# A change to a kernel

A Trainium2 kernel in raw Bass. Each change is traced through the code before it is run; then its result is given, and at the end why.

## The inputs

From the reference program:

~~~python
D_MODEL = 1024
BATCH = 1
SEQ = 256
DEPTH = 2
BRANCH_WIDTH = 512
N_BRANCHES = 3
SWA_Q_HEADS = 8
SWA_KV_HEADS = 2
SWA_GROUP = SWA_Q_HEADS // SWA_KV_HEADS
SWA_HEAD_DIM = BRANCH_WIDTH // SWA_Q_HEADS
WINDOW = 128
N_BUCKETS = 32
MAX_DISTANCE = 128
CONV_CHANNELS = BRANCH_WIDTH
CONV_WIDTH = 31
MLA_HEADS = 8
MLA_Q_RANK = 256
MLA_KV_RANK = 128
MLA_NOPE_DIM = 64
MLA_ROPE_DIM = 32
MLA_V_DIM = BRANCH_WIDTH // MLA_HEADS
ROPE_THETA = 10000.0
Q_BLOCK = 128
D_FF = 4 * D_MODEL
EPS = 1e-6
NEG_INF = -1e30
IN_SPLIT_SIZES = (
    SWA_Q_HEADS * SWA_HEAD_DIM,
    SWA_KV_HEADS * SWA_HEAD_DIM,
    SWA_KV_HEADS * SWA_HEAD_DIM,
    2 * CONV_CHANNELS,
    MLA_Q_RANK,
    MLA_KV_RANK,
    MLA_ROPE_DIM,
    N_BRANCHES * D_MODEL,
)
IN_COLS = sum(IN_SPLIT_SIZES)
IN_SPLIT_POINTS = tuple(sum(IN_SPLIT_SIZES[: i + 1]) for i in range(len(IN_SPLIT_SIZES) - 1))
GRID_W = 64
CTX_LEN = 256
RET_HEADS = 4
RET_DK = 128
RET_DV = 128
RET_CHUNK = 128
NA_HEADS = 8
def setup_inputs(seed=0):
    out = dict(first_inputs(seed))
    for name, value in second_inputs(seed + 1).items():
        if name != "x":
            out[name + "_2"] = value
    return out
def setup_inputs(seed=0):
    import zlib
    import numpy as np
    out = dict(_drawn_inputs(seed))
    spreads = {}
    factors = {'swa_sinks': 7.705,
     'g_q_norm': 8.0,
     'g_kv_norm': 4.817,
     'b_dw': 2.871,
     'b_conv_ln': 5.753,
     'ctx_2': 3.421,
     'b_mod_2': 5.042,
     'ab_log_decay_2': 28.64,
     'ab_rpb_2': 64.0,
     'pool_scale_2': 5.812,
     'moe_b_r1_2': 40.706,
     'moe_b_r2_2': 46.406}
    for name, (base, spread) in spreads.items():
        noise = np.random.default_rng([zlib.crc32(name.encode()), seed]).standard_normal(out[name].shape)
        drawn = base * np.exp(spread * noise) if base else spread * noise
        out[name] = jnp.asarray(drawn.astype(out[name].dtype))
    for name, factor in factors.items():
        out[name] = (out[name] * factor).astype(out[name].dtype)
    return out
~~~

## The kernel

This version passes the check below. Parts that the changes do not touch are left out, as marked.

~~~python
from contextlib import ExitStack
import numpy as np
import concourse.bass as bass
from concourse import mybir
F32 = mybir.dt.float32
F32R = mybir.dt.float32r
I32 = mybir.dt.int32
ALU = mybir.AluOpType
ACT = mybir.ActivationFunctionType
AX = mybir.AxisListType
P = 128
T = 256
# ... lines 13 to 26 left out
EXPERTS, GROUPS, PER_GROUP = 32, 4, 8
RET = 4
GRID = 64
POOL_SIZES = (2, 4, 8, 16)
CW = 4096
RING = 4
# ... lines 33 to 35 left out
GATE_UNITS = {u: 12 + i for i, u in enumerate((0, 1, 2, 3, 4, 6, 8, 10, 12, 14))}
MOD_UNITS = {u: i for i, u in enumerate((1, 3, 5, 7, 9, 11, 13, 15, 16, 17))}
# ... lines 38 to 46 left out
PLACE = {what: n for n, what in enumerate(layer_order())}
LAYER_CHUNKS = len(PLACE)
C_AB = LAYERS * LAYER_CHUNKS
C_ABOUT = C_AB + AB_CHUNKS
C_POOL = C_ABOUT + 2
N_CHUNKS = C_POOL + 1
EXPERT_CHUNKS = 3
GROUP_OF = 4
# ... lines 55 to 60 stand in the diff
    return chunk_of(layer, "in", pair // 2)
def chunk_mlp(layer):
    return chunk_of(layer, "mlp")
BRANCH_ORDER = (0, 2, 1)
def columns(spec):
    at, out = 0, {}
    for name, n in spec:
        out[name] = (at, at + n)
        at += n
    return out, at
# ... lines 71 to 76 left out
CONST, N_CONST = columns([
    ("ident", P), ("ones", P), ("mask_cur", P), ("mask_prev", P), ("lower", P),
    ("swap64", P), ("before", P), ("slot_no", SLOTS), ("full", MAX_ROUNDS), ("na_mask", GRID), ("rope_freq", 1), ("rope_sign", 1), ("sum4", 2), ("left_f", 2), ("left_b", 2),
# ... lines 80 to 89 left out
def shape_constants():
# ... lines 91 to 100 left out
    put("before", p[:, None] < p[None, :])
    put("slot_no", np.arange(SLOTS)[None, :])
    put("full", SLOTS * np.arange(MAX_ROUNDS)[None, :])
# ... lines 104 to 130 left out
    cos, sin = np.cos(ang).T, np.sin(ang).T
    put2("axial_cos", np.concatenate([cos, cos]))
    put2("axial_sin", np.concatenate([-sin, sin]))
    counts = np.zeros((P, 4, T), np.float32)
    for g, w in enumerate(POOL_SIZES):
# ... lines 136 to 141 stand in the diff
        self.sems, self.count, self.at = {}, {}, {}
        self.engine, self.owner = None, {}
    def sem(self, kind):
        if kind not in self.sems:
            self.sems[kind] = self.stack.enter_context(self.nc.semaphore(kind))
        return self.sems[kind]
    def give(self, ins, kind, *key):
        assert self.owner.setdefault(kind, self.engine) == self.engine, f"{kind}: one engine raises a semaphore"
        self.count[kind] = self.count.get(kind, 0) + 1
        if key:
            self.at[(kind, *key)] = (kind, self.count[kind])
        ins.then_inc(self.sem(kind), 1)
        return self.count[kind]
    def note(self, event, kind, value):
        self.at[event] = (kind, value)
    def of(self, *event):
        if self.counted:
            return self.counted[event]
        return self.at.get(event, ("not_counted_yet", 1))
    def wait(self, eng, *event):
        kind, value = self.of(*event)
        eng.wait_ge(self.sem(kind), value)
    def base(self, kind, value=None):
# ... lines 165 to 167 left out
def two_blocks_kernel(nc, stream, experts, tokens, ctx_tokens, params, consts, consts2, pool_counts, positions,
                      na_bias, out, counted):
    stack = ExitStack()
    with stack:
        def sb(name, shape, dt=F32):
            return stack.enter_context(nc.sbuf_tensor(name, shape, dt))
        S = Signals(nc, stack, counted)
        shared = {"ring": [P, RING, CW], "h": [P, KT, T], "scratch": [P, KT, T], "arena": [P, 14464], "smax": [P, 6, 512]}
        with ExitStack() as first_names:
            whole = {n: first_names.enter_context(nc.sbuf_tensor(n, v, F32)) for n, v in shared.items()}
        split = {n: sb(f"{n}_split", v, F32R) for n, v in shared.items()}
        ring = whole["ring"]
        x = sb("x", [P, KT, T])
        h = whole["h"]
        scratch = whole["scratch"]
        wide = sb("wide", [P, 8192])
        arena = whole["arena"]
        smax = whole["smax"]
        stat = sb("stat", [P, 2, 512])
        small = sb("small", [P, 384])
# ... lines 188 to 190 left out
        banks = [stack.enter_context(nc.psum_tensor(f"bank{i}", [P, 512], F32)) for i in range(4)]
# ... lines 192 to 195 left out
        def cst(name, i=0, n=None):
            a, b = CONST[name]
            return con[:, a + i:(b if n is None else a + i + n)]
        ident, ones = cst("ident"), cst("ones")
        def carve(tensor, spec):
            at, views = 0, {}
            for name, *dims in spec:
                n = int(np.prod(dims))
                v = tensor[:, at:at + n]
                if len(dims) > 1:
                    v = v.rearrange("p (a b) -> p a b", a=dims[0])
                views[name] = v
                at += n
            return views
        A = carve(arena, [("qa", 4, T), ("ka", T), ("va", 2, P), ("cq", 2, T), ("ckv", T), ("qn", 4, T),
# ... lines 211 to 214 left out
        HI = carve(split["arena"], [("up", 2, CW // 2), ("down", 2, CW // 2)])
        B = carve(arena, [("rq", 4, T), ("rk", 4, T), ("rv", 2, 512), ("nq", 4, T), ("nk", 4, T),
                          ("nv", 2, 512), ("rg", 4, T), ("rkc", 2, 512), ("rvc", 2, 512), ("nkc", 4, T),
                          ("nvc", 2, 512), ("yn", 4, T), ("con2", N_CONST2)])
        PL = carve(arena, [("pad", 1, T + 16), ("lvl", 2, T + 16), ("z", KT, T), ("counts", 4, T)])
        gates = wide[:, 0:24 * T].rearrange("p (a b) -> p a b", a=24)
# ... lines 221 to 227 stand in the diff
        rounds_i = sb("rounds", [P, 2], I32)
        hid = smax
        def flat2(v):
            return v.rearrange("p a b -> p (a b)")
        def rounds_of(eng, i):
            S.wait(eng, "rounds", i)
            return eng.value_load(rounds_i[0:1, 0:1], min_val=1, max_val=MAX_ROUNDS)
# ... lines 235 to 242 left out
        def bank_of(*fill):
            kind_bank = S.of("bank", *fill)
            return banks[kind_bank[1] % 4]
        def open_bank(pe, *fill):
            b = fills["n"] % 4
            last = fills["free"][b]
            if last is not None:
                S.wait(pe, "read", *last)
# ... lines 251 to 253 left out
            return banks[b]
# ... lines 255 to 262 left out
        def _(sp):
            S.engine = "sync"
            def load_chunk(n, frees=None):
                if n >= RING:
                    S.wait(sp, "chunk_used", n - RING)
                if n == C_POOL:
# ... lines 269 to 286 stand in the diff
                more = sp.value_load(rounds_i[0:1, 1:2], min_val=0, max_val=MAX_ROUNDS - 1)
                with sp.If(more > 0):
                    with sp.Fori(0, more) as rnd:
                        with sp.Fori(0, TURNS) as g:
                            turn(rnd * TURNS + g + TURNS, g)
            sp.dma_start(con[:, :], consts).then_inc(S.sem("consts_landed"), 16)
            sp.dma_start(x[:, :, :], tokens).then_inc(S.sem("tokens_landed"), 16)
            sp.dma_start(par[:, :], params).then_inc(S.sem("params_landed"), 16)
            n = 0
            while n < N_CHUNKS:
                mlp = [l for l in range(LAYERS) if n == chunk_mlp(l) + RING]
                if n == C_POOL:
                    load_experts(0)
                if mlp:
                    kind, done = S.of("mlp_done_base", mlp[0])
                    with sp.Fori(0, MLP_CHUNKS // 4 - 1) as i:
                        for j in range(4):
                            sp.wait_ge(S.sem("mlp_chunk_done"), i * 4 + (done + j + 1))
                            src = stream[bass.ds(i * 4 + (n + j), 1), :, :].rearrange("a p c -> p (a c)")
                            sp.dma_start(ring[:, (n + j) % RING, :], src)\
                              .then_inc(S.sem(f"slot_landed{(n + j) % RING}"), 16)
                    n += MLP_CHUNKS - RING
# ... lines 309 to 312 left out
            S.wait(sp, "x_normed", "post", 1, 1)
            sp.dma_start(out, x[:, :, :]).then_inc(S.sem("stored"), 16)
            sp.wait_ge(S.sem("stored"), 16)
        @block.gpsimd
        def _(pool):
            S.engine = "gpsimd"
# ... lines 319 to 327 stand in the diff
            S.wait(pool, "x_normed", "final")
            pool.dma_start(scratch[:, :, :], ctx_tokens).then_inc(S.sem("ctx_landed"), 16)
            S.wait(pool, "x_normed", "post", 0, 0)
            pool.dma_start(PL["counts"], pool_counts.rearrange("p (a b) -> p a b", a=4))\
# ... lines 332 to 334 left out
        def _(pe):
            S.engine = "tensor"
            def chunk(n):
                pe.wait_ge(S.sem(f"slot_landed{n % RING}"), 16 * (n // RING + 1))
                return ring[:, n % RING, :]
            def used_with(n, kind, value):
                S.note(("chunk_used", n), kind, value)
            def product(dst, terms, first=True):
                for i, (a, b) in enumerate(terms):
                    mm = pe.matmul(dst, a, b, start=(first and i == 0), stop=(i == len(terms) - 1))
                return mm
            def over_features(src, tiles, *fill, halves=1, squares_of=None):
                bank = open_bank(pe, *fill)
                if squares_of:
                    for k in range(0, tiles[0], 2):
                        S.wait(pe, "squares", *squares_of, k // 2)
                        for q in range(k, k + 2):
                            mm = pe.matmul(bank[:, 0:T], ones, src(0, q), start=(q == 0), stop=(q == tiles[0] - 1))
                    filled(mm, *fill)
                    return
                for j in range(halves):
                    mm = product(bank[:, j * T:(j + 1) * T], [(ones, src(j, k)) for k in range(tiles[j])])
                filled(mm, *fill)
            def rms_sum(tag):
                over_features(lambda j, k: scratch[:, k, :], [KT], "sum", *tag, squares_of=tag)
            def transposed(dst, src):
                return pe.transpose(dst, src, ident)
            def column_pair(src, n, col, *fill):
                w = chunk(n).rearrange("p (k c) -> p k c", k=KT)
                bank = open_bank(pe, *fill)
                for j in range(2):
                    c = (col + j) * P
                    mm = product(bank[:, j * T:(j + 1) * T], [(w[:, k, c:c + P], src[:, k, :]) for k in range(KT)])
                filled(mm, *fill)
            pe.wait_ge(S.sem("consts_landed"), 16)
            def in_pair(l, pair):
# ... lines 371 to 373 left out
                for j in range(2):
                    c = ((pair % 2) * 2 + j) * P
                    if pair == 2 and j == 1:
                        for t in range(2):
                            mm = product(bank[:, T + t * P:T + (t + 1) * P],
                                         [(h[:, k, t * P:(t + 1) * P], w[:, k, c:c + P]) for k in range(KT)])
                    elif not (pair == 4 and j == 1):
                        mm = product(bank[:, j * T:(j + 1) * T], [(w[:, k, c:c + P], h[:, k, :]) for k in range(KT)])
                filled(mm, "in", l, pair)
                used_with(n, *S.at[("filled", "in", l, pair)])
            def latent_up(l):
# ... lines 385 to 390 left out
                for i in range(2):
                    bank = open_bank(pe, "qn", l, i)
                    for j in range(2):
                        c = (2 * i + j) * P
                        mm = product(bank[:, j * T:(j + 1) * T], [(wq[:, k, c:c + P], cq[:, k, :]) for k in range(2)])
# ... lines 396 to 432 left out
            def turn(l, u):
                S.wait(pe, "probs", l, u)
                bank = open_bank(pe, "t", l, u)
                for i in range(3):
                    mm = transposed(bank[:, i * P:(i + 1) * P], smax[:, u % 4, i * P:(i + 1) * P])
                filled(mm, "t", l, u)
# ... lines 439 to 462 left out
            def to_model(src, chunk_at, wait_for, *fill):
# ... lines 464 to 488 left out
            def mlp(l):
# ... lines 490 to 511 left out
                def down(i, j):
                    slot = (n0 + j) % RING
                    pe.wait_ge(S.sem("mlp_low"), i * 8 + (lb + 2 * j + 2))
                    pe.wait_ge(S.sem("mlp_hidden"), i * 4 + (rb + j + 1))
                    lo = split["ring"][:, slot, 2048:4096].rearrange("p (f c) -> p f c", f=2)
                    hi = HI["down"][:, j % 2, :].rearrange("p (f c) -> p f c", f=2)
                    for f in range(2):
                        v = slice(f * T, (f + 1) * T)
                        for m in range(KT):
                            c = slice(m * P, (m + 1) * P)
                            mm = three(sums[m // 2][:, (m % 2) * T:(m % 2 + 1) * T], hi[:, f, c], lo[:, f, c],
                                       split["smax"][:, 2 + j % 2, v], split["smax"][:, 4 + j % 2, v], False, False)
                    mm.then_inc(S.sem("mlp_chunk_done"), 1)
# ... lines 525 to 658 left out
            for i in range(2):
                bank = open_bank(pe, "ret", i)
                for j in range(2):
# ... lines 662 to 666 left out
                    at = smax[:, 2 + hd, :]
# ... lines 668 to 671 left out
            for what, src in (("sum", lambda hd: B["rkc"].rearrange("p a (b t) -> p (a b) t", b=2)[:, hd, :]),
                              ("sum2", lambda hd: scratch[:, hd, :])):
                for i in range(2):
# ... lines 675 to 679 left out
                    for j in range(2):
                        mm = product(bank[:, j * T:(j + 1) * T], [(ones, src(2 * i + j))])
                    filled(mm, what, "head", i)
            def na_scores(u):
# ... lines 684 to 690 left out
                product(bank[:, 0:T], [(q, B["nk"][a:a + HD, hd // 2, :])])
                mm = product(bank[:, T:2 * T], [(q, B["nkc"][a:a + HD, hd // 2, :])])
# ... lines 693 to 699 left out
            def na_weigh(u):
# ... lines 701 to 704 left out
                mm = product(sums[u // 4][a:a + HD, t * P:(t + 1) * P],
# ... lines 706 to 718 left out
            to_model(lambda k: (B["rg"] if k < 4 else B["yn"])[:, k % 4, :], lambda half: C_ABOUT + half,
                     [("ret_ready", 0), ("y_ready", "na")], "ab_out")
            def layer_norm_sums(i, s):
                S.wait(pe, "added", i, s)
                over_features(lambda j, k: x[:, k, :], [KT], "sum", "post", i, s)
                over_features(lambda j, k: scratch[:, k, :], [KT], "sum2", "post", i, s, squares_of=("post", i, s))
            def moe(i):
                S.wait(pe, "h_ready", "mod", i, 1)
                bank = open_bank(pe, "router", i)
                for t in range(2):
                    mm = product(bank[:, t * 64:t * 64 + 36],
                                 [(h[:, k, t * P:(t + 1) * P], prm("w_router", (i * KT + k) * 36, 36)) for k in range(KT)])
                filled(mm, "router", i)
                for t in range(2):
                    for half in range(2):
                        bank = open_bank(pe, "rows", i, t, half)
                        for k in range(4):
                            mm = transposed(bank[:, k * P:(k + 1) * P], h[:, 4 * half + k, t * P:(t + 1) * P])
                        filled(mm, "rows", i, t, half)
                zero_sums("x_added", 1, "mlp") if i == 0 else zero_sums("added", 0, 1)
                S.wait(pe, "members", i)
                bank = open_bank(pe, "rank", i)
                product(bank[:, 0:32], [(cst("before"), member[:, 0, :])])
                product(bank[:, 32:64], [(ones, member[:, 0, :]), (cst("before"), member[:, 1, :])])
                filled(product(bank[:, 64:96], [(ones, member[:, 0, :]), (ones, member[:, 1, :])]), "rank", i)
                S.wait(pe, "rows_kept", i, 1, 1)
                banks_free()
                def raised(kind, it, add, per_turn):
                    pe.wait_ge(S.sem(f"moe{i}_{kind}"), it * per_turn + add)
# ... lines 748 to 765 stand in the diff
                        w = landed(it, 3 * e + c).rearrange("p (k c) -> p k c", k=4)
                        for kk in range(4):
# ... lines 768 to 810 stand in the diff
                fills["n"] = 0
                fills["free"] = [None] * 4
            layer_norm_sums(0, 0)
            moe(0)
            layer_norm_sums(0, 1)
            w = chunk(C_POOL)[:, 0:2048].rearrange("p (g k c) -> p g k c", g=4, k=2)
            for g in range(4):
                S.wait(pe, "pooled", g)
                bank = open_bank(pe, "pool", g)
                for j in range(2):
                    mm = product(bank[:, j * T:(j + 1) * T],
                                 [(w[:, g, k, j * P:(j + 1) * P], PL["z"][:, 2 * g + k, :]) for k in range(2)])
                filled(mm, "pool", g)
            used_with(C_POOL, *S.at[("filled", "pool", 3)])
            layer_norm_sums(1, 0)
            moe(1)
            layer_norm_sums(1, 1)
        @block.scalar
        def _(act):
# ... lines 830 to 835 left out
            def copy_out(dst, src, kind, key, fill, scale=None):
                bank = take(act, *fill)
                ins = act.activation(dst, src(bank), ACT.Copy, scale=1.0 if scale is None else scale)
                read(kind, S.give(ins, kind, *key), *fill)
            def first_steps():
# ... lines 841 to 848 left out
                act.activation(A["sin"], scratch[:, 0, :], ACT.Sin)
                S.give(act.activation(A["cos"], scratch[:, 1, :], ACT.Sin, bias=float(np.pi / 2)), "rope_tables", 0)
            def copy_mod(l, c):
# ... lines 852 to 857 left out
                S.give(act.activation(A["mod_rows"][:, c % 2, :], bank[:, :], ACT.Copy), "mod_copied", l, c)
# ... lines 859 to 871 left out
            def turned(l, u, n):
# ... lines 873 to 875 left out
                ins = act.activation(smax[:, 4 + u % 2, 0:n], bank[:, 0:n], ACT.Copy)
# ... lines 877 to 887 left out
            def block_1(l):
# ... lines 889 to 951 left out
                def high(i, j, part):
                    slot = (n0 + j) % RING
                    act.wait_ge(S.sem(f"slot_landed{slot}"), i * 16 + 16 * ((n0 + j) // RING + 1))
# ... lines 955 to 957 left out
                    act.activation(HI[("up", "down")[part]][:, j % 2, :], ring[:, slot, 2048 * part:2048 * part + 2048],
                                   ACT.Copy).then_inc(S.sem("mlp_high"), 1)
                def step(i, last=False):
                    for j in range(4):
# ... lines 962 to 966 left out
                        act.activation(hid[:, j % 2, :], banks[j][:, :], ACT.Relu).then_inc(S.sem("relued"), 1)
# ... lines 968 to 993 left out
            for d, name in enumerate(("dec_f", "dec_b")):
# ... lines 995 to 998 left out
            for d, name in enumerate(("left_f", "left_b")):
                for hd in range(RET):
                    ins = act.activation(small[:, 96 + 2 * (4 * d + hd):98 + 2 * (4 * d + hd)], cst(name), ACT.Exp,
# ... lines 1002 to 1031 left out
            for u in range(16 + 3):
# ... lines 1033 to 1038 left out
                if 2 <= u < 18:
                    turned("na", u - 2, 512)
                if u >= 3 and (u - 3) % 4 == 3:
                    pair = (u - 3) // 4
                    S.wait(act, "filled", "y", "na", pair)
                    ins = act.activation(B["yn"][:, pair, :], sums[pair][:, 0:T], ACT.Copy)
                    if pair == 3:
                        S.give(ins, "y_ready", "na")
            def moe(i):
                for t in range(2):
                    for half in range(2):
                        copy_out(M["by_token"][:, t, 512 * half:512 * half + 512], lambda b: b[:, :], "rows_kept",
                                 (i, t, half), ("rows", i, t, half))
                S.wait(act, "router_shifted", i)
                S.give(act.activation(small[:, 0:8], small[:, 0:8], ACT.Exp), "router_exps", i)
                S.wait(act, "top_shifted", i)
                S.give(act.activation(small[:, 8:10], small[:, 8:10], ACT.Exp), "top_exps", i)
# ... lines 1056 to 1070 stand in the diff
            root(("post", 1, 0))
            moe(1)
            root(("post", 1, 1))
        @block.vector
        def _(dve):
# ... lines 1076 to 1086 left out
            def squares(src, tag, tiles=KT):
                for k in range(0, tiles, 2):
                    v = flat(src[:, k:k + 2, :])
                    S.give(dve.tensor_tensor(flat(scratch[:, k:k + 2, :]), v, v, ALU.mult), "squares", *tag, k // 2)
# ... lines 1091 to 1110 left out
            def first_steps():
# ... lines 1112 to 1115 left out
                turns = scratch[:, 3, :]
                link(dve.tensor_copy(A["pk"], pos_i[:, 0:T]))
                link(dve.tensor_scalar(scratch[:, 0, :], A["pk"], cst("rope_freq"), None, ALU.mult))
                link(dve.tensor_scalar(turns, scratch[:, 0, :], float(1 / (2 * np.pi)), 12582912.0, ALU.mult, ALU.add))
                link(dve.tensor_scalar(turns, turns, -12582912.0, None, ALU.add))
                c1 = 6.28125
                link(dve.scalar_tensor_tensor(out=scratch[:, 0, :], in0=turns, scalar=-c1, in1=scratch[:, 0, :],
                                              op0=ALU.mult, op1=ALU.add))
                link(dve.scalar_tensor_tensor(out=scratch[:, 0, :], in0=turns, scalar=-float(2 * np.pi - c1),
                                              in1=scratch[:, 0, :], op0=ALU.mult, op1=ALU.add))
                link(dve.tensor_scalar(scratch[:, 0, :], scratch[:, 0, :], 3.1415925, -3.1415925, ALU.min, ALU.max))
                link(dve.tensor_scalar(scratch[:, 1, :], scratch[:, 0, :], -1.0, None, ALU.mult))
                give_link(dve.tensor_tensor(scratch[:, 1, :], scratch[:, 0, :], scratch[:, 1, :], ALU.min), "angles", 0)
                S.wait(dve, "rope_tables", 0)
                link(dve.tensor_scalar(A["sin"], A["sin"], cst("rope_sign"), None, ALU.mult))
                S.wait(dve, "decay_ln", 0)
                link(dve.tensor_scalar(one_minus, small[:, 32:40], -1.0, 1.0, ALU.mult, ALU.add))
                link(dve.tensor_scalar(equal, one_minus, 0.0, None, ALU.is_equal))
# ... lines 1134 to 1176 left out
            def conv_taps(l, n):
                i = conv_at.setdefault(l, 0)
                for i in range(i, min(i + n, TAPS * CT)):
                    tap, j = i // CT, i % CT
                    acc = A["conv"][:, j, :]
                    src = A["u"][:, j, tap:tap + T]
# ... lines 1183 to 1359 left out
                    ins = dve.tensor_tensor(flat(split["scratch"][:, 2 * i:2 * i + 2, :]), v,
                                            flat(split["h"][:, 2 * i:2 * i + 2, :]).bitcast(F32), ALU.subtract)
# ... lines 1362 to 1372 left out
                    dve.tensor_tensor(split["ring"][:, slot, 2048 * part:2048 * part + 2048], v,
                                      HI[("up", "down")[part]][:, j % 2, :].bitcast(F32), ALU.subtract)\
# ... lines 1375 to 1434 left out
            for which in ("rk", "rq"):
                for i in range(2):
                    bank = take(dve, "swap", which, i)
                    src = B[which][:, 2 * i:2 * i + 2, :]
# ... lines 1439 to 1465 left out
            for hd in range(RET):
                bank = take(dve, "att", hd)
                at = smax[:, 2 + hd, :]
# ... lines 1469 to 1550 left out
            def one_hot(dst, vals, top, rank, tmp, tmp1, n):
# ... lines 1552 to 1555 left out
                link(dve.tensor_tensor(dst, tmp, tmp1.unsqueeze(2).to_broadcast([P, 2, n]), ALU.is_equal))
            def route(i):
# ... lines 1558 to 1573 left out
                one_hot(oh4, g, m4, cst("rank4").rearrange("p (a b) -> p a b", a=2), tmp4, c4, GROUPS)
                S.give(dve.tensor_tensor(small[:, 0:8].rearrange("p (a b) -> p a b", a=2), g,
                                         m4.unsqueeze(2).to_broadcast([P, 2, 4]), ALU.subtract), "router_shifted", i)
                for t in range(2):
                    ins = dve.tensor_tensor(prod[:, t], lg[:, t, 4:36].rearrange("p (g e) -> p g e", g=4),
                                            oh4[:, t].unsqueeze(2).to_broadcast([P, 4, 8]), ALU.mult)
                link(ins)
                link(dve.tensor_reduce(le, prod.rearrange("p t g e -> p t e g"), AX.X, ALU.add))
                rank8 = cst("rank8").rearrange("p (a b) -> p a b", a=2)
# ... lines 1583 to 1588 left out
                for t in range(2):
                    ins = dve.tensor_tensor(member[:, t, :].rearrange(by_group, g=4),
                                            tmp8[:, t].unsqueeze(1).to_broadcast([P, 4, 8]),
                                            oh4[:, t].unsqueeze(2).to_broadcast([P, 4, 8]), ALU.mult)
# ... lines 1593 to 1600 left out
                link(dve.tensor_tensor(oh1, oh1, w1.unsqueeze(2).to_broadcast([P, 2, 8]), ALU.mult))
                link(dve.tensor_tensor(oh2, oh2, w2.unsqueeze(2).to_broadcast([P, 2, 8]), ALU.mult))
                link(dve.tensor_tensor(oh1, oh1, oh2, ALU.add))
                for t in range(2):
                    ins = dve.tensor_tensor(weight_of[:, t, :].rearrange(by_group, g=4),
                                            oh1[:, t].unsqueeze(1).to_broadcast([P, 4, 8]),
                                            oh4[:, t].unsqueeze(2).to_broadcast([P, 4, 8]), ALU.mult)
                link(ins)
                bank = take(dve, "rank", i)
                dve.scalar_tensor_tensor(out=flat2(rank), in0=bank[:, 0:64], scalar=1.0, in1=flat2(member),
# ... lines 1611 to 1613 left out
                read("dve_read", n, "rank", i)
                dve.wait_ge(S.sem("dve_read"), n)
                link(dve.tensor_scalar(flat2(rank), flat2(rank), -1.0, None, ALU.add))
                link(dve.tensor_scalar(small[:, 16:16 + MAX_ROUNDS], cst("full"), fullest, None, ALU.is_lt))
                link(dve.tensor_reduce(more[:, 0:1], small[:, 16:16 + MAX_ROUNDS], AX.X, ALU.add))
                link(dve.tensor_scalar(more[:, 0:1], more[:, 0:1], 1.0, None, ALU.max))
                link(dve.tensor_scalar(more[:, 1:2], more[:, 0:1], -1.0, None, ALU.add))
                give_link(dve.tensor_copy(rounds_i[:, :], more), "rounds", i)
            def moe(i):
# ... lines 1623 to 1650 stand in the diff
                S.wait(dve, "moe_summed", i)
                residual(i, 1, 5, lambda b: (sums[b], None), None)
                post_norm(i, 1)
            moe(0)
            give_link(modulate(h, x, 1, 0, 1), "h_ready", "mod", 1, 0)
# ... lines 1656 to 1658 left out
            for k in range(KT):
                g = k // 2
                link(dve.tensor_copy(pad[:, 8:8 + T], h[:, k, :]))
                cur, at, left, right = pad, 8, 1, 0
                lo, hi = 0, T + 16
                for level in range(g + 1):
                    half = POOL_SIZES[level] // 2
                    left, right = (1, 0) if level == 0 else (half // 2, half // 2)
# ... lines 1667 to 1683 left out
            moe(1)
# ... lines 1685 to 1690 left out
def pack_weights(a):
    out = np.zeros((N_CHUNKS, P, CW), np.float32)
    def put(n, v, at=0):
        v = v.reshape(P, -1)
        out[n, :, at:at + v.shape[1]] = v
    r = np.arange
    for l in range(LAYERS):
# ... lines 1698 to 1707 left out
        for i, cols in enumerate(tiles):
# ... lines 1709 to 1725 left out
        for half in range(2):
            put(chunk_of(l, "out", half), w[:, :, 512 * half:512 * half + 512])
        up, down = by_partition(a["w_up"][l]), by_partition(a["w_down"][l])
# ... lines 1729 to 1737 left out
    for c, at in enumerate(order):
        put(C_AB + c, w[:, :, at:at + 512])
    w = by_partition(a["ab_w_out_2"][0])
    for half in range(2):
# ... lines 1742 to 1773 left out
def pack_neighbour_bias(rpb):
    out = np.zeros((P, HEADS, 6, GRID), np.float32)
    for p in range(P):
        half, qc = p // GRID, p % GRID
# ... lines 1778 to 1798 left out
    ins = {}
    for name, (shape, dtype) in shapes.items():
        ins[name] = nc.dram_tensor(f"in_{name}", shape, mybir.dt.from_np(dtype), kind="ExternalInput").ap()
# ... lines 1802 to 1809 left out
    for _ in range(2):
        nc = bacc.Bacc("TRN2", target_bir_lowering=False, num_devices=1)
        ins, out = program(nc, shapes)
# ... lines 1813 to 1816 left out
~~~

## The check

Each version is built for the chip and then run in the instruction-level simulator with its race detector on. The run must end, and the outputs must be finite and agree with the reference within bounds. A version can fail by a data race, a semaphore race, a deadlock, NaN or inf, wrong values, a read of memory that it has not written, or a refusal by the build. The simulator fills memory that was never written with NaN and refuses most reads of bytes that still belong to an earlier tile.

## Change 1, to the kernel above

~~~diff
--- before.py
+++ after.py
@@ -55,6 +55,7 @@
 TURNS = EXPERTS // GROUP_OF
 SLOTS = 64
 MAX_ROUNDS = T // SLOTS
+EXPERT_RING = 6
 def chunk_of(layer, what, n=0):
     return LAYER_CHUNKS * layer + PLACE[what, n]
 def chunk_in(layer, pair):
@@ -136,6 +137,7 @@
         lo, hi = np.clip(t - w // 2, 0, T), np.clip(t + w - w // 2, 0, T)
         counts[:, g] = 1.0 / (hi - lo)
     return c, c2, counts.reshape(P, 4 * T)
+FREED_BY = ("half_done", "up_done", "down_done")
 class Signals:
     def __init__(self, nc, stack, counted):
         self.nc, self.stack, self.counted = nc, stack, counted
@@ -221,7 +223,13 @@
         wbias = wide[:, 24 * T:32 * T].rearrange("p (h a b) -> p h a b", h=HEADS, a=2)
         W2 = carve(wide, [("nbias", HEADS, 6 * GRID), ("decay", RET, 384), ("qd", 8, T), ("state", 8, P)])
         M = carve(wide, [("by_token", 2, D), ("gathered", KT, GROUP_OF * SLOTS), ("place", 2, GROUP_OF * SLOTS),
-                         ("weighted", 2, GROUP_OF * 2 * SLOTS), ("turned", 512), ("y", 512), ("silu", T), ("hidden", T)])
+                         ("weighted", 2, GROUP_OF * 2 * SLOTS), ("turned", 2, 512), ("y", 512), ("silu", T), ("hidden", T)])
+        M2 = carve(scratch.rearrange("p a b -> p (a b)"),
+                   [("place", 2, GROUP_OF * SLOTS), ("weighted", 2, GROUP_OF * 2 * SLOTS)])
+        gathered = [M["gathered"], h]
+        placed_at = [M["place"], M2["place"]]
+        weighted_at = [M["weighted"], M2["weighted"]]
+        expert_slots = [ring[:, 0, :], ring[:, 1, :], ring[:, 2, :], arena[:, 4096:8192], arena[:, 8192:12288], ring[:, 3, :]]
         weight_of = smax[:, 0, 0:64].rearrange("p (t e) -> p t e", t=2)
         member = smax[:, 0, 64:128].rearrange("p (t e) -> p t e", t=2)
         rank = smax[:, 0, 128:192].rearrange("p (t e) -> p t e", t=2)
@@ -269,18 +277,20 @@
                     S.wait(sp, "moe_summed", 0)
                 sp.dma_start(ring[:, n % RING, :], stream[n]).then_inc(S.sem(f"slot_landed{n % RING}"), 16)
             def load_experts(i):
-                S.wait(sp, "chunk_used", C_POOL - 1 if i == 0 else C_POOL)
-                def turn(it, turn_no):
+                def turn(it, turn_no, first=False):
                     for q in range(EXPERT_CHUNKS * GROUP_OF):
                         e, t = q // EXPERT_CHUNKS, q % EXPERT_CHUNKS
-                        if t == 0:
-                            sp.wait_ge(S.sem(f"moe{i}_down_done"), it * 4 + (e + 1))
-                        else:
-                            sp.wait_ge(S.sem(f"moe{i}_up_done"), it * 4 + (e + 2))
+                        if first and i and q == EXPERT_RING - 1:
+                            S.wait(sp, "chunk_used", C_POOL)
+                        if not first or e >= 2:
+                            sp.wait_ge(S.sem(f"moe{i}_{FREED_BY[t]}"), it * 4 + (e - 1))
                         n = i * EXPERTS * EXPERT_CHUNKS + q
                         src = experts[bass.ds(turn_no * 12 + n, 1), :, :].rearrange("a p c -> p (a c)")
-                        sp.dma_start(ring[:, q % RING, :], src).then_inc(S.sem(f"moe{i}_landed{q % RING}"), 16)
-                turn(0, 0)
+                        sp.dma_start(expert_slots[q % EXPERT_RING], src)\
+                          .then_inc(S.sem(f"moe{i}_landed{q % EXPERT_RING}"), 16)
+                if i == 0:
+                    S.wait(sp, "chunk_used", C_POOL - 1)
+                turn(0, 0, first=True)
                 with sp.Fori(1, TURNS) as g:
                     turn(g, g)
                 S.wait(sp, "rounds", i)
@@ -319,9 +329,6 @@
             pool.dma_start(pos_i[:, :], positions).then_inc(S.sem("positions_landed"), 16)
             S.give(pool.memset(cond[:, :, :], 0.0), "cond_zeroed", 0)
             S.give(pool.memset(A["u"][:, :, 0:30], 0.0), "pad_zeroed", "conv")
-            for i in range(2):
-                for j, kind in enumerate(("down_done", "down_done", "up_done", "up_done")):
-                    pool.memset(small[:, 120 + 4 * i + j:121 + 4 * i + j], 0.0).then_inc(S.sem(f"moe{i}_{kind}"), 1)
             S.wait(pool, "x_added", 1, "mlp")
             pool.dma_start(B["con2"], consts2).then_inc(S.sem("consts2_landed"), 16)
             pool.dma_start(W2["nbias"], na_bias).then_inc(S.sem("na_bias_landed"), 16)
@@ -748,18 +755,15 @@
                 def give(ins, kind):
                     ins.then_inc(S.sem(f"moe{i}_{kind}"), 1)
                 def landed(it, q):
-                    raised(f"landed{q % RING}", it, 16 * (q // RING + 1), 48)
-                    return ring[:, q % RING, :]
-                def gather(it):
-                    raised("placed", it, 1, 1)
-                    for j in range(4):
-                        bank = banks[3 - j]
-                        for a in range(2):
-                            k = 2 * j + a
-                            mm = product(bank[:, a * T:(a + 1) * T],
-                                         [(M["by_token"][:, t, k * P:(k + 1) * P], M["place"][:, t, :]) for t in range(2)])
-                        give(mm, "gather_done")
-                def gate_up(it, e):
+                    raised(f"landed{q % EXPERT_RING}", it, 16 * (q // EXPERT_RING + 1), 32)
+                    return expert_slots[q % EXPERT_RING]
+                def gather(buf, j, bank):
+                    for a in range(2):
+                        k = 2 * j + a
+                        mm = product(bank[:, a * T:(a + 1) * T],
+                                     [(M["by_token"][:, t, k * P:(k + 1) * P], placed_at[buf][:, t, :]) for t in range(2)])
+                    give(mm, "gather_done")
+                def gate_up(it, e, buf):
                     if e == 0:
                         raised("gather_kept", it, 4, 4)
                     for c in range(2):
@@ -768,43 +772,55 @@
                             k = 4 * c + kk
                             for half in range(2):
                                 mm = pe.matmul(banks[0][64 * half:64 * half + 64, :],
-                                               M["gathered"][:, k, e * SLOTS:(e + 1) * SLOTS],
+                                               gathered[buf][:, k, e * SLOTS:(e + 1) * SLOTS],
                                                w[:, kk, 512 * half:512 * half + 512], start=(k == 0), stop=(k == KT - 1))
-                    give(mm, "up_done")
-                def turn(it, e):
+                        give(mm, FREED_BY[c])
+                def turn(it, e, buf):
                     raised("hidden", it, e + 1, 4)
                     for j in range(2):
                         transposed(banks[1][:, j * P:(j + 1) * P], M["hidden"][:, j * P:(j + 1) * P])
                     for t in range(2):
                         mm = transposed(banks[1][:, T + t * P:T + (t + 1) * P],
-                                        M["weighted"][:, t, 2 * e * SLOTS:2 * (e + 1) * SLOTS])
+                                        weighted_at[buf][:, t, 2 * e * SLOTS:2 * (e + 1) * SLOTS])
                     give(mm, "turn_done")
                 def down(it, e):
                     raised("turned", it, e + 1, 4)
                     w = landed(it, 3 * e + 2).rearrange("p (k c) -> p k c", k=4)
                     for k in range(4):
-                        hT = M["turned"][:, (k % 2) * P + (k // 2) * 64:(k % 2) * P + (k // 2) * 64 + 64]
+                        at = (k % 2) * P + (k // 2) * 64
                         for half in range(2):
-                            mm = pe.matmul(banks[2][64 * half:64 * half + 64, :], hT, w[:, k, 512 * half:512 * half + 512],
-                                           start=(k == 0), stop=(k == 3))
+                            mm = pe.matmul(banks[2][64 * half:64 * half + 64, :], M["turned"][:, e % 2, at:at + 64],
+                                           w[:, k, 512 * half:512 * half + 512], start=(k == 0), stop=(k == 3))
                     give(mm, "down_done")
-                def spread(it, e):
-                    raised("y_kept", it, e + 1, 4)
+                def spread(before):
                     for m in (0, 4, 1, 5, 2, 6, 3, 7):
                         a, c = 64 * (m // 4), (m % 4) * P
                         pe.matmul(sums[m // 2][:, (m % 2) * T:(m % 2 + 1) * T], M["y"][a:a + 64, c:c + P],
-                                  M["turned"][a:a + 64, T:2 * T], start=False, stop=False, skip_group_check=True)
-                with pe.Fori(0, rounds_of(pe, i)) as rnd:
-                    with pe.Fori(0, TURNS) as g:
-                        it = rnd * TURNS + g
-                        gather(it)
-                        for e in range(GROUP_OF):
-                            gate_up(it, e)
-                            if e:
-                                spread(it, e - 1)
-                            turn(it, e)
-                            down(it, e)
-                        spread(it, GROUP_OF - 1)
+                                  M["turned"][a:a + 64, before, T:2 * T], start=False, stop=False, skip_group_check=True)
+                def experts_of(it, buf, last=False):
+                    for e in range(GROUP_OF):
+                        gate_up(it, e, buf)
+                        if not last:
+                            if e == 0:
+                                raised("placed", it, 2, 1)
+                            raised("gather_kept", it, 4 + e, 4)
+                            gather(1 - buf, e, banks[3])
+                        turn(it, e, buf)
+                        raised("y_kept", it, e + 1, 4)
+                        spread((e + 1) % 2)
+                        down(it, e)
+                rounds = rounds_of(pe, i)
+                with pe.Fori(0, rounds) as rnd:
+                    raised("placed", rnd, 1, TURNS)
+                    for j in range(4):
+                        gather(0, j, banks[3 - j])
+                    with pe.Fori(0, TURNS // 2 - 1) as g:
+                        for b in range(2):
+                            experts_of(rnd * TURNS + g * 2 + b, b)
+                    experts_of(rnd * TURNS + (TURNS - 2), 0)
+                    experts_of(rnd * TURNS + (TURNS - 1), 1, last=True)
+                pe.wait_ge(S.sem(f"moe{i}_y_kept"), rounds * EXPERTS + 1)
+                spread(1)
                 for b in range(4):
                     mm = pe.matmul(sums[b][:, :], S_zero, con[:, 0:512], start=False, stop=True, skip_group_check=True)
                 S.give(mm, "moe_summed", i)
@@ -1056,15 +1072,12 @@
                 with act.Fori(0, rounds_of(act, i)) as rnd:
                     with act.Fori(0, TURNS) as g:
                         it = rnd * TURNS + g
-                        for j in range(4):
-                            act.wait_ge(S.sem(f"moe{i}_gather_done"), it * 4 + (j + 1))
-                            act.activation(flat2(M["gathered"][:, 2 * j:2 * j + 2, :]), banks[3 - j][:, :], ACT.Copy)\
-                               .then_inc(S.sem(f"moe{i}_gather_kept"), 1)
                         for e in range(GROUP_OF):
-                            act.wait_ge(S.sem(f"moe{i}_up_done"), it * 4 + (e + 3))
+                            act.wait_ge(S.sem(f"moe{i}_up_done"), it * 4 + (e + 1))
                             act.activation(M["silu"], banks[0][:, 0:T], ACT.Silu).then_inc(S.sem(f"moe{i}_silued"), 1)
                             act.wait_ge(S.sem(f"moe{i}_turn_done"), it * 4 + (e + 1))
-                            act.activation(M["turned"], banks[1][:, :], ACT.Copy).then_inc(S.sem(f"moe{i}_turned"), 1)
+                            act.activation(M["turned"][:, e % 2, :], banks[1][:, :], ACT.Copy)\
+                               .then_inc(S.sem(f"moe{i}_turned"), 1)
             root(("post", 0, 0))
             moe(0)
             root(("post", 0, 1))
@@ -1623,28 +1636,46 @@
                 give_link(modulate(h, x, i, 3, 4), "h_ready", "mod", i, 1)
                 scale_x()
                 route(i)
+                def place(it, g, buf):
+                    four = [P, GROUP_OF, SLOTS]
+                    for t in range(2):
+                        ranks = rank[:, t, bass.ds(g * 4, 4)].unsqueeze(2).to_broadcast(four)
+                        ins = dve.tensor_tensor(placed_at[buf][:, t, :].rearrange("p (e s) -> p e s", e=GROUP_OF),
+                                                cst("slot_no").unsqueeze(1).to_broadcast(four), ranks, ALU.is_equal)
+                    ins.then_inc(S.sem(f"moe{i}_placed"), 1)
+                    dve.wait_ge(S.sem(f"moe{i}_placed"), it + 1)
+                    twice = [P, GROUP_OF, 2, SLOTS]
+                    for t in range(2):
+                        w = weight_of[:, t, bass.ds(g * 4, 4)].unsqueeze(2).unsqueeze(3).to_broadcast(twice)
+                        at = placed_at[buf][:, t, :].rearrange("p (e s) -> p e s", e=GROUP_OF).unsqueeze(2)
+                        ins = dve.tensor_tensor(weighted_at[buf][:, t, :].rearrange("p (e a s) -> p e a s", e=GROUP_OF, a=2),
+                                                at.to_broadcast(twice), w, ALU.mult)
+                def keep_gathered(it, j, buf, bank):
+                    dve.wait_ge(S.sem(f"moe{i}_gather_done"), it * 4 + (j + 1))
+                    dve.tensor_copy(flat2(gathered[buf][:, 2 * j:2 * j + 2, :]), bank[:, :])\
+                       .then_inc(S.sem(f"moe{i}_gather_kept"), 1)
+                def experts_of(it, g, buf, last=False):
+                    if not last:
+                        place(it + 1, g + 1, 1 - buf)
+                    for e in range(GROUP_OF):
+                        dve.wait_ge(S.sem(f"moe{i}_silued"), it * 4 + (e + 1))
+                        dve.tensor_tensor(M["hidden"], banks[0][:, T:2 * T], M["silu"], ALU.mult)\
+                           .then_inc(S.sem(f"moe{i}_hidden"), 1)
+                        if not last:
+                            keep_gathered(it + 1, e, 1 - buf, banks[3])
+                        dve.wait_ge(S.sem(f"moe{i}_down_done"), it * 4 + (e + 1))
+                        dve.tensor_copy(M["y"], banks[2][:, :]).then_inc(S.sem(f"moe{i}_y_kept"), 1)
+                dve.memset(M["turned"][:, 1, :], 0.0)
+                dve.memset(M["y"], 0.0).then_inc(S.sem(f"moe{i}_y_kept"), 1)
                 with dve.Fori(0, rounds_of(dve, i)) as rnd:
-                    with dve.Fori(0, TURNS) as g:
-                        it = rnd * TURNS + g
-                        four = [P, GROUP_OF, SLOTS]
-                        for t in range(2):
-                            ranks = rank[:, t, bass.ds(g * 4, 4)].unsqueeze(2).to_broadcast(four)
-                            ins = dve.tensor_tensor(M["place"][:, t, :].rearrange("p (e s) -> p e s", e=GROUP_OF),
-                                                    cst("slot_no").unsqueeze(1).to_broadcast(four), ranks, ALU.is_equal)
-                        ins.then_inc(S.sem(f"moe{i}_placed"), 1)
-                        dve.wait_ge(S.sem(f"moe{i}_placed"), it + 1)
-                        twice = [P, GROUP_OF, 2, SLOTS]
-                        for t in range(2):
-                            w = weight_of[:, t, bass.ds(g * 4, 4)].unsqueeze(2).unsqueeze(3).to_broadcast(twice)
-                            place = M["place"][:, t, :].rearrange("p (e s) -> p e s", e=GROUP_OF).unsqueeze(2)
-                            dve.tensor_tensor(M["weighted"][:, t, :].rearrange("p (e a s) -> p e a s", e=GROUP_OF, a=2),
-                                              place.to_broadcast(twice), w, ALU.mult)
-                        for e in range(GROUP_OF):
-                            dve.wait_ge(S.sem(f"moe{i}_silued"), it * 4 + (e + 1))
-                            dve.tensor_tensor(M["hidden"], banks[0][:, T:2 * T], M["silu"], ALU.mult)\
-                               .then_inc(S.sem(f"moe{i}_hidden"), 1)
-                            dve.wait_ge(S.sem(f"moe{i}_down_done"), it * 4 + (e + 3))
-                            dve.tensor_copy(M["y"], banks[2][:, :]).then_inc(S.sem(f"moe{i}_y_kept"), 1)
+                    place(rnd * TURNS, 0, 0)
+                    for j in range(4):
+                        keep_gathered(rnd * TURNS, j, 0, banks[3 - j])
+                    with dve.Fori(0, TURNS // 2 - 1) as g:
+                        for b in range(2):
+                            experts_of(rnd * TURNS + g * 2 + b, g * 2 + b, b)
+                    experts_of(rnd * TURNS + (TURNS - 2), TURNS - 2, 0)
+                    experts_of(rnd * TURNS + (TURNS - 1), TURNS - 1, 1, last=True)
                     dve.tensor_scalar(flat2(rank), flat2(rank), -float(SLOTS), None, ALU.add)\
                        .then_inc(S.sem(f"moe{i}_ranks_left"), 1)
                     dve.wait_ge(S.sem(f"moe{i}_ranks_left"), rnd + 1)
~~~

### Trace

1. Hunks in order.
- `EXPERT_RING = 6`.
- `FREED_BY`: new semaphore `moe{i}_half_done`.
- Carving: `turned` doubled; `M2` in `scratch`; `gathered[1] = h`; `expert_slots` = ring 0, 1, 2, `arena[:, 4096:8192]`, `arena[:, 8192:12288]`, ring 3.
- Sync `load_experts`: six slots, new waits, the `C_POOL` wait moved to q = 5.
- GpSimd: the pre-increments of `down_done` and `up_done` removed.
- PE: `landed`, `gather(buf, j, bank)`, buffers by parity.
- PE: `half_done`/`up_done` given per c, `spread(before)`, pipelined loop, banks 0 to 3.
- ScalarE: gather copy removed, `up_done` wait now e + 1, `turned[e % 2]`.
- VectorE: `place`, `keep_gathered`, two memsets, one seeding `y_kept`.

2. Space. With D = 1024, `M` needs 2048 + 2048 + 512 + 1024 + 1024 + 512 + 256 + 256 = 7680 of 8192 columns. `M2` needs 1536 of 2048. Arena slots end at 12288 of 14464. `h` is [P, 8, 256] like `M["gathered"]`. Everything fits.

3. Slot reuse. Chunk q = 3e + t takes slot q % 6, last held by expert e − 2, part t, global number 4·it + e − 2. Its release is count 4·it + e − 1, which is the wait. it = 0, e = 2 waits 1; it = 1, e = 0 waits 3; it = 7, e = 3 waits 30. PE gives `half_done` after c = 0, `up_done` after c = 1, `down_done` after `down`, each once per expert. Each slot lands twice a turn, 32, matching `16 * (q // 6 + 1)` with 32 per turn. A slot's second DMA waits for the PE's use of the first, so no two are in flight on one semaphore. The counts agree.

4. First loads for i = 0. `S.wait(sp, "chunk_used", C_POOL - 1)` precedes them. That chunk is the second half of `ab_out`, whose matmuls read `B["rg"]` (arena 6144:7168) and `B["yn"]` (11264:12288). The Trainium skill, TensorE: Matmul & The Clock Gate, states that matmuls start and end in program order, so the PE's arena reads are complete, assuming the event is noted on the last such matmul; those lines (464 to 488) are left out.

5. First loads for i = 1. The old line `S.wait(sp, "chunk_used", C_POOL ...)` now stands only before q = 5. Which slot does the pool chunk hold? `C_POOL % RING` depends on `LAYER_CHUNKS` and `AB_CHUNKS`, which are left out; the code assumes 3. `load_chunk(C_POOL)` waits `moe_summed` 0 on the sync queue, so q = 0 to 4 follow every PE read of moe 0. Do arena slots hit the pool buffers? `PL` ends at 272 + 544 + 2048 + 1024 = 3888, below 4096. `con2` begins at 12288, after slot 4. No overlap is printed; the views `B` below 12288 belong to work before moe 0.

6. Gather pipeline. Per turn `gather_done` and `gather_kept` rise by 4. Round start: PE waits `placed` ≥ 8·rnd + 1, fills banks 3, 2, 1, 0; VectorE copies each after `gather_done` ≥ 4·it + j + 1. `gate_up` e = 0 waits `gather_kept` ≥ 4·it + 4 before writing bank 0, and `turn` later writes bank 1. In the steady state, bank 3 is rewritten after `gather_kept` ≥ 4·it + 4 + e: it = 0, e = 1 needs 5, the copy of gather 5. it = 6, e = 3 needs 31. Turn 7 gathers nothing, and the total is 32 per round. Bank 3 is guarded.

7. Does `keep_gathered` into `h` race with readers of `h`? The PE read `h` in router and `rows`, before the gather that raises `gather_done`. Later, copy (it + 1, e) writes `gathered[1 - buf]`, last read by `gate_up` of turn it − 1, which precedes that gather on the PE. `modulate` wrote `h` on VectorE before `h_ready`. After moe 0, `modulate(h, ...)` rewrites it, after `moe_summed`. The completion chain holds.

8. `place(it + 1)` overwrites `placed_at[1 - buf]` and `weighted_at[1 - buf]`. It follows VectorE's wait `down_done` ≥ 4·it; `down(it − 1, 3)` follows `turn(it − 1, 3)` and all earlier gathers. At a new round, `place(8, 0, 0)` follows the wait on `down(7, 3)`. `scratch` held squares read by the PE in `layer_norm_sums(i, 0)`, before `rank`, which VectorE takes in `route`. `weighted` has no increment of its own; the PE reads it after `hidden`, raised by a later instruction of the same in-order queue. The wait `placed` ≥ it + 1 counts 1, 2, ..., 8, then 9 for round 1. All ordered.

9. Banks 0 to 2 and `y`. With n = 4·it + e:
- `gate_up(n)` rewrites bank 0 after `turn(n − 1)` waited `hidden`, which follows `silued`.
- `turn(n)` rewrites bank 1 after `down(n − 1)` waited `turned` ≥ n.
- `down(n)` rewrites bank 2 after `y_kept` ≥ n + 1: the seed plus n copies, so copy n − 1 is done.
- VectorE's copy n into `M["y"]` waits `down_done` ≥ n + 1, and `spread` precedes `down(n)`.
- ScalarE writes `turned[n % 2]` after `turn_done` n + 1; its readers `down(n − 2)` and the spread in step n − 1 come earlier on the PE.
- `silu` is rewritten after `up_done` n + 1, behind the PE's wait on `hidden` n.
- `hidden` is rewritten after `silued` n + 1, behind `turn(n − 1)`.
Each has its edge.

10. Round boundary. The gather of round 1 writes banks 3, 2, 1, 0 after `placed` ≥ 9. `place(8)` comes after the copy of bank 2 on VectorE's queue, and its increment fires later than that copy ends. Bank 1's ScalarE read was waited by `down(31)`. The y of expert 31 is spread at e = 0 of the next round with `turned[1]`, not yet overwritten. No bank is shared at that point.

11. The seed. At n = 0, `spread(1)` reads `M["y"]` and `turned[:, 1]`, both zeroed before `y_kept` = 1, and adds zero. Do the memsets hit live data? In `wide` they cover 6144:7168; the block's earlier view `W2` is finished with by `ab_out`, and for i = 1 the PE's last `spread` precedes `moe_summed` 0, which VectorE waited. ScalarE first writes `turned[1]` at n = 1, after that spread. The final wait `rounds * 32 + 1` equals the total, and `spread(1)` matches expert 31's parity.

12. Removed seeds. The waiters on `up_done` and `down_done` are sync, ScalarE and VectorE, all renumbered to unseeded counts in steps 3 and 9. Is there a cycle? PE at e waits `gather_kept` 4 + e, given in VectorE's step e − 1; `keep_gathered` waits a gather issued before `turn`, needing `placed`, raised at the turn's start, and waits that rest on earlier steps. No cycle forms.

13. Legality. VectorE copies fp32 from PSUM; memsets target SBUF; `rounds * EXPERTS + 1` is a register expression; `g * 4` is a constant or a loop value. Register use grows with unrolling, and the Trainium skill does not say what the limit is.

14. Weighing. No printed line gives a certain fault. The riskiest new accesses are the early loads for i = 1 into ring 0 to 2 and the arena, closed by the `moe_summed` 0 wait in `load_chunk(C_POOL)` and by `PL` ending at 3888, provided the pool chunk sits in ring slot 3. The remaining risk is a data race from a missing edge in left-out lines. The forecast is a pass.

Verdict before the run: it passes the check (chance of passing: 66 in 100).

### Result

The version passed the check. It also gave the right result on a Trainium2 chip.

## Why change 1 passed

A near version failed with a semaphore race:

~~~text
SemaphoreRace: PE (I-4794) increments semaphore 110:moe0_half_done from 2 to 3 and is not ordered after SP (I-307)'s wait for it >= 2, which can be met by Pool (I-873) (incremented it to 2) and also by this update: on hardware the wait may pass after either.
~~~

From that version to this one:

~~~diff
--- before.py
+++ after.py
@@ -283,5 +283,6 @@
                         if first and i and q == EXPERT_RING - 1:
                             S.wait(sp, "chunk_used", C_POOL)
-                        sp.wait_ge(S.sem(f"moe{i}_{FREED_BY[t]}"), it * 4 + (e + 1))
+                        if not first or e >= 2:
+                            sp.wait_ge(S.sem(f"moe{i}_{FREED_BY[t]}"), it * 4 + (e - 1))
                         n = i * EXPERTS * EXPERT_CHUNKS + q
                         src = experts[bass.ds(turn_no * 12 + n, 1), :, :].rearrange("a p c -> p (a c)")
@@ -329,7 +330,4 @@
             S.give(pool.memset(cond[:, :, :], 0.0), "cond_zeroed", 0)
             S.give(pool.memset(A["u"][:, :, 0:30], 0.0), "pad_zeroed", "conv")
-            for i in range(2):
-                for j, kind in enumerate(FREED_BY + FREED_BY):
-                    pool.memset(small[:, 112 + 6 * i + j:113 + 6 * i + j], 0.0).then_inc(S.sem(f"moe{i}_{kind}"), 1)
             S.wait(pool, "x_added", 1, "mlp")
             pool.dma_start(B["con2"], consts2).then_inc(S.sem("consts2_landed"), 16)
@@ -1076,5 +1074,5 @@
                         it = rnd * TURNS + g
                         for e in range(GROUP_OF):
-                            act.wait_ge(S.sem(f"moe{i}_up_done"), it * 4 + (e + 3))
+                            act.wait_ge(S.sem(f"moe{i}_up_done"), it * 4 + (e + 1))
                             act.activation(M["silu"], banks[0][:, 0:T], ACT.Silu).then_inc(S.sem(f"moe{i}_silued"), 1)
                             act.wait_ge(S.sem(f"moe{i}_turn_done"), it * 4 + (e + 1))
@@ -1666,5 +1664,5 @@
                         if not last:
                             keep_gathered(it + 1, e, 1 - buf, banks[3])
-                        dve.wait_ge(S.sem(f"moe{i}_down_done"), it * 4 + (e + 3))
+                        dve.wait_ge(S.sem(f"moe{i}_down_done"), it * 4 + (e + 1))
                         dve.tensor_copy(M["y"], banks[2][:, :]).then_inc(S.sem(f"moe{i}_y_kept"), 1)
                 dve.memset(M["turned"][:, 1, :], 0.0)
~~~

The weakest place was the release counters of the six slots in the first turn. The message shows the rule: an increment that a wait did not count, and that could meet it in place of one that it counted, must be ordered after the wait or after the increments that the wait counted.

The near version had GpSimd seed each `FREED_BY` semaphore twice, and sync waited `it * 4 + (e + 1)`. At it = 0, e = 1 that is `moe0_half_done` ≥ 2, meant for the second seed (I-873). The PE's first `half_done` (I-4794, 2 to 3) needs only chunk q = 0, issued after the wait for 1. One seed plus that increment also makes 2.

This version removes the seeds, skips the wait with `if not first or e >= 2`, and waits `it * 4 + (e - 1)`, the release by expert e − 2: 1, then 2, then 3 at it = 1, e = 0. ScalarE and VectorE drop from `e + 3` to `e + 1`. Only the PE raises these counters. The `y_kept` seed comes from VectorE, which raises all of `y_kept`.

The original kernel also had seeds. There q = 1 waited `up_done` ≥ 2, the last seed, before any PE increment was possible, which likely protected it. The flagged wait guards no occupied slot, so the near version is likely harmless on a chip (not run).

The trace in hindsight. Steps 3 and 12 decided it: the unseeded counts 1, 3 and 30 match the releases, and every waiter was renumbered. Step 12 asked only about counts and cycles, not whether, where two engines raise one counter, an uncounted increment is ordered after the wait or after the increments it counted, which is the fault of the near version; step 14 ranked the early loads for i = 1 as riskiest instead. Step 4 rested on left-out lines for where `chunk_used` is noted, and step 5 on the pool chunk sitting in ring slot 3. The race-free run supports both for the simulator, and the build settles the register doubt of step 13.

To carry over. When a ring's release semaphore is seeded by one engine and raised by another, check for each first-trip wait whether the second engine's first increment is ordered after that wait or after the seeds that it counts. Where seeds are removed and first-trip waits skipped, recount every waiter's value.
